# A change to a kernel

A Trainium2 kernel in raw Bass. Each change is traced through the code before it is run; then its result is given, and at the end why.

## The inputs

From the reference program:

~~~python
D_MODEL = 1024
BATCH = 1
SEQ = 512
DEPTH = 2
N_EVEN = (DEPTH + 1) // 2
N_ODD = DEPTH // 2
MEM_LEN = 256
XA_HEADS = 4
XA_HEAD_DIM = D_MODEL // XA_HEADS
POOL_W = D_MODEL // 2
POOL_WINDOWS = (2, 4, 8, 16)
N_POOL_GROUPS = len(POOL_WINDOWS)
POOL_GROUP = POOL_W // N_POOL_GROUPS
CONV_W = D_MODEL // 2
CONV_K = 31
MLA_HEADS = 16
QK_NOPE = 64
QK_ROPE = 32
V_HEAD = 64
Q_LORA = 384
KV_LORA = 256
ROPE_THETA = 10000.0
Q_BLOCK = 128
MLA_SCALE = 1.0 / math.sqrt(QK_NOPE + QK_ROPE)
D_FF = 2816
FFN_CONV_K = 3
EPS = 1e-6
NEG = -1e30
DEPTH_2 = 1
HEAD_DIM = 64
SB_HEADS = 8
SW_HEADS = 8
SW_KV_HEADS = 2
SB_WIDTH = SB_HEADS * HEAD_DIM
SW_WIDTH = SW_HEADS * HEAD_DIM
SW_KV_WIDTH = SW_KV_HEADS * HEAD_DIM
MIX_WIDTH = SB_WIDTH + SW_WIDTH
WINDOW = 128
BLOCK = 128
RMS_EPS = 1e-6
NEG_INF = -1e30
IN_SPLIT_SIZES = (SB_WIDTH, SB_WIDTH, SB_WIDTH, SB_WIDTH, SW_WIDTH, SW_KV_WIDTH, SW_KV_WIDTH, SW_WIDTH)
IN_WIDTH = 4 * SB_WIDTH + 2 * SW_WIDTH + 2 * SW_KV_WIDTH
def setup_inputs(seed=0):
    out = dict(first_inputs(seed))
    for name, value in second_inputs(seed + 1).items():
        if name != "x":
            out[name + "_2"] = value
    return out
def setup_inputs(seed=0):
    import zlib
    import numpy as np
    out = dict(_drawn_inputs(seed))
    spreads = {}
    factors = {'norm_mix_g': 7.031,
     'norm_xa_g': 8.0,
     'norm_mem_g': 8.0,
     'norm_ffn_g': 4.887,
     'ffn_conv_b': 8.0,
     'pool_scale': 8.0,
     'conv_dw_b': 8.0,
     'conv_ln_g': 8.0,
     'conv_ln_b': 8.0,
     'mla_q_norm_g': 8.0,
     'mla_kv_norm_g': 8.0,
     'final_norm_g': 2.717,
     'b_ada_2': 8.0,
     'norm_g_2': 8.0,
     'sinks_2': 64.0,
     'final_g_2': 27.961}
    for name, (base, spread) in spreads.items():
        noise = np.random.default_rng([zlib.crc32(name.encode()), seed]).standard_normal(out[name].shape)
        drawn = base * np.exp(spread * noise) if base else spread * noise
        out[name] = __import__('jax').numpy.asarray(drawn.astype(out[name].dtype))
    for name, factor in factors.items():
        out[name] = (out[name] * factor).astype(out[name].dtype)
    return out
~~~

## The kernel

This version passes the check below. Parts that the changes do not touch are left out, as marked.

~~~python
import concourse.bass as bass
from concourse import mybir
from contextlib import ExitStack
P = 128
D = 1024
T = 512
DT = D // P
MEM = 256
XH = 4
XHD = D // XH
FF = 2816
FT = FF // P
CK = 31
MH = 16
NOPE, ROPE, VD = 64, 32, 64
QL, KVL = 384, 256
QKD = NOPE + ROPE
MLA_SCALE = QKD ** -0.5
# ... lines 19 to 24 left out
NB = T // P
# ... lines 26 to 29 left out
FIRST, COUNT = {}, {}
NSLAB = 0
for _name, _count in STAGES:
    FIRST[_name], COUNT[_name] = NSLAB, _count
# ... lines 34 to 36 left out
def is_ada(n):
    return 0 <= n - FIRST["ada"] < COUNT["ada"]
TILES = {"ada": 0, "down0": 8, "down1": 8, "ukv": 24}
TILE0 = {}
_t = 0
for _name, _count in STAGES:
    TILE0[_name] = _t
# ... lines 44 to 50 stand in the diff
    NORM0[_name], NORMI[_name], NORMT[_name] = _t, _i, _count
    if _name not in POOLED:
        _t += _count
PROW = {"norm_mix_g": (0, 0), "norm_xa_g": (0, 16), "norm_mem_g": (0, 32), "norm_ffn_g": (0, 48),
# ... lines 55 to 73 left out
def build(nc, ins, out):
# ... lines 75 to 80 left out
    MUL, ADD, SUB, MAX = ALU.mult, ALU.add, ALU.subtract, ALU.max
    ctx = ExitStack()
    with ctx:
# ... lines 84 to 91 left out
        def sb(name, shape, dt=f32):
            here = top[0]
            top[0] += size(shape)
            return at(name, shape, here, dt)
        x = sb("x", [P, DT, T])
        h_hi = sb("h_hi", [P, DT, T], f32r)
        h_lo = sb("h_lo", [P, DT, T], f32r)
        raw = [sb(f"w_raw{i}", [P, SLAB]) for i in range(2)]
        w_hi = [sb(f"w_hi{i}", [P, SLAB], f32r) for i in range(2)]
        w_lo = [sb(f"w_lo{i}", [P, SLAB], f32r) for i in range(2)]
        memn = sb("memn", [P, DT, MEM])
        fb = [sb(f"fb{i}", [P, T]) for i in range(2)]
        sq = [sb(f"sq{i}", [P, T]) for i in range(2)]
        rstd = sb("rstd", [P, T])
# ... lines 106 to 112 stand in the diff
        gs2 = sb("gs2", [P, DT])
        eps = sb("eps", [P, 1])
# ... lines 115 to 120 stand in the diff
        esink = sb("esink", [P, 2, NB])
        arena = top[0]
        def area():
            here = [arena]
            def put(name, shape, dt=f32):
                o = here[0]
                here[0] += size(shape)
                return at(name, shape, o, dt)
            return put, here
        put, _ = area()
        x_nat = put("x_nat", [P, NB, D])
# ... lines 132 to 137 stand in the diff
        u_pad = put("u_pad", [P, 4, 16 + T])
        pool_a = put("pool_a", [P, 16 + T])
        pool_b = put("pool_b", [P, 16 + T])
        pooled = put("pooled", [P, T])
# ... lines 142 to 152 left out
        put, here = area()
# ... lines 154 to 157 left out
        put, here = area()
# ... lines 159 to 161 left out
        put, here = area()
        lk = put("mla_k", [P, MH, T])
        lv = put("mla_v", [P, NB, MH * VD])
        lq = put("mla_q", [P, 4, T])
# ... lines 166 to 168 left out
        lp = put("mla_p", [P, 2, 10 * P])
# ... lines 170 to 177 left out
        pos_i = put("pos_i", [P, T], i32)
# ... lines 179 to 183 left out
        put, here = area()
# ... lines 185 to 197 left out
        before = put("before", [P, P])
# ... lines 199 to 202 left out
        bank = [ctx.enter_context(nc.psum_tensor(f"bank{i}", [P, T], f32)) for i in range(8)]
        stat = bank[7]
        def sem(name):
            return ctx.enter_context(nc.semaphore(name))
        masks_ready = sem("masks_ready")
# ... lines 208 to 212 left out
        small_loaded = sem("small_loaded")
# ... lines 214 to 224 left out
        slab_half = sem("slab_half")
        tile_free = sem("tile_free")
# ... lines 227 to 229 left out
        stat_done = sem("stat_done")
        sqrt_done = sem("sqrt_done")
        scaled = sem("scaled")
        split_hi = sem("split_hi")
        split_lo = sem("split_lo")
# ... lines 235 to 237 left out
        fin_done = sem("fin_done")
# ... lines 239 to 276 left out
        g_lo_done = sem("g_lo_done")
        sin_done = sem("sin_done")
        pos_loaded = sem("pos_loaded")
# ... lines 280 to 285 stand in the diff
        lmax_done = sem("lmax_done")
        lexp_done = sem("lexp_done")
        lp_ready = sem("lp_ready")
# ... lines 289 to 322 left out
        def wait(eng, s, value):
            if value > 0:
                eng.wait_ge(s, value)
        def hold(eng, s, value):
            if isinstance(value, int):
                wait(eng, s, value)
# ... lines 329 to 331 left out
        def param(name, i=0):
            j, r = PROW[name]
            return prm[:, j, r + i:r + i + 1]
# ... lines 335 to 348 left out
        QOFF = [0, P, 3 * P, 6 * P]
# ... lines 350 to 374 left out
            return tile_free, TILE0["dq"] + i + 1 + (3 if name == "ckv" else 0)
        NORM_SRC = {"mem": (lambda i: memn[:, i, :], MEM, D), "cq": (lambda i: cq_raw[:, i, :], T, QL),
                    "ckv": (lambda i: ckv_raw[:, i, :], T, KVL)}
        for _n in NORM0:
            NORM_SRC.setdefault(_n, (lambda i: x[:, i, :], T, D))
        NORM_DST = {"cq": (cq_hi, cq_lo), "ckv": (ckv_hi, ckv_lo)}
        NORM_GAIN = {"mix0": ("norm_mix_g", 0), "mix1": ("norm_mix_g", 8), "xa0": ("norm_xa_g", 0),
                     "xa1": ("norm_xa_g", 8), "ffn0": ("norm_ffn_g", 0), "ffn1": ("norm_ffn_g", 8),
                     "cq": ("mla_q_norm_g", 0), "ckv": ("mla_kv_norm_g", 0), "final1": ("final_norm_g", 0),
# ... lines 384 to 394 stand in the diff
                    break
            s = n - FIRST[stage]
            def cols(w, start, width, rows=None):
                return w.rearrange("(k p) n -> p k n", p=P)[:, :, start:start + width], w.shape[0] // P, width
# ... lines 399 to 443 left out
        def _(sp):
# ... lines 445 to 447 left out
            def load(n):
                src, nk, width = slab_source(n)
# ... lines 450 to 454 left out
            def load_up(layer):
                n0 = FIRST[f"up{layer}"]
                w = ins["ffn_w_up"][layer].rearrange("(k p) (a s n) -> p a s k n", p=P, a=2, n=256)
                with sp.Fori(0, COUNT[f"up{layer}"] // 2) as it:
                    for u in range(2):
                        hold(sp, lo_done, 2 * it + (splits_before(n0 + u - 2) + 1))
                        src = w[:, 1 - u, bass.ds(it, 1)].rearrange("p s k n -> p (s k) n")
# ... lines 462 to 479 left out
        def _(pool):
# ... lines 481 to 483 left out
            pool.dma_start(sinks[:, :], ins["sinks_2"].broadcast_to([P, SWH])).then_inc(small_loaded, 16)
            pool.dma_start(rope_c[64:96, :], ins["rope_const"]).then_inc(small_loaded, 16)
            pool.dma_start(pw_raw[:, :, :], ins["pool_w"][0].rearrange("g c d -> c g d")).then_inc(poolw_loaded, 16)
            nc.gpsimd.memset(ident[:, :], 0.0).then_inc(iota_ready, 1)
            nc.gpsimd.memset(ones[:, :], 1.0).then_inc(masks_ready, 1)
            nc.gpsimd.memset(later[:, :], 0.0).then_inc(iota_ready, 1)
            nc.gpsimd.iota(iota_i[:, :], pattern=[[-1, 2 * P]], base=P, channel_multiplier=1).then_inc(iota_ready, 1)
            pool.wait_ge(iota_ready, 3)
            nc.gpsimd.affine_select(out=ident[:, :], in_=ident[:, :], compare_op=ALU.not_equal, fill=1.0, base=0,
                                    pattern=[[-1, P]], channel_multiplier=1).then_inc(masks_ready, 1)
            nc.gpsimd.affine_select(out=later[:, :], in_=later[:, :], compare_op=ALU.is_ge, fill=NEG, base=0,
                                    pattern=[[-1, P]], channel_multiplier=1).then_inc(masks_ready, 1)
# ... lines 496 to 500 left out
            nc.gpsimd.affine_select(out=relm[:, :], in_=relm[:, :], compare_op=ALU.is_gt, fill=-NEG, base=0,
                                    pattern=[[1, 2 * P]], channel_multiplier=-1).then_inc(masks_ready, 1)
# ... lines 503 to 505 left out
            nc.gpsimd.tensor_copy(inv16[:, :], iota_i[:, 0:16]).then_inc(masks_ready, 1)
            nc.gpsimd.memset(eps[:, :], EPS).then_inc(masks_ready, 1)
# ... lines 508 to 512 left out
            def link(ins_):
                step[0] += 1
                ins_.then_inc(pool_step, 1)
                pool.wait_ge(pool_step, step[0])
# ... lines 517 to 523 stand in the diff
                        link(nc.gpsimd.tensor_tensor(acc, src(i), src(i), MUL))
# ... lines 525 to 531 stand in the diff
            pool.wait_ge(stat_done, 1)
            pool.wait_ge(consts_done, 1)
            for g, w in enumerate(WINDOWS):
                pool.wait_ge(tile_free, TILE0["pc_in"] + 8 + g + 1)
                wait(pool, pooled_ready, g)
                src, n = u_pad[:, g, :], 1
                bufs = [pool_a, pool_b]
                while n < w:
                    dst = bufs[0]
                    link(nc.gpsimd.tensor_tensor(dst[:, 2 * n - 1:], src[:, 2 * n - 1:], src[:, n - 1:16 + T - n], ADD))
                    src, n = dst, 2 * n
                    bufs.reverse()
                dst = bufs[0]
                link(nc.gpsimd.tensor_scalar(dst[:, 16:], src[:, 16:], 1.0 / w, 1.0, MUL, MUL))
                link(nc.gpsimd.tensor_tensor(dst[:, 16:16 + w], src[:, 16:16 + w], inv16[:, 0:w], MUL))
                wait(pool, poollo_done, g)
                nc.gpsimd.tensor_tensor(pooled[:, :], dst[:, 16:], u_pad[:, g, 16:], SUB).then_inc(pooled_ready, 1)
            squares("xa0")
            squares("ffn0")
# ... lines 551 to 556 stand in the diff
                link(nc.gpsimd.tensor_tensor(lsh[h % 2][64:96, :], lsh[h % 2][64:96, :], r_sin[64:96, :], MUL))
                link(nc.gpsimd.tensor_tensor(q, q, r_cos[64:96, :], MUL))
                nc.gpsimd.tensor_tensor(q, q, lsh[h % 2][64:96, :], ADD).then_inc(q_ready, 1)
            squares("xa1")
            squares("ffn1")
            pool.wait_ge(tile_free, TILE0["down1"] + 8)
# ... lines 563 to 575 left out
        def _(pe):
            def mm(o, w, v, start, stop_, **kw):
                return nc.tensor.matmul(o, w, v, start=start, stop=stop_, **kw)
            def slab_tile(stage, n, tile, o, nk, weights, operand, ready=None, first=True, last=True, k0=0, inc=1,
                          inc_sem=None, shift=0, free=True):
# ... lines 581 to 592 left out
                m.then_inc(inc_sem or slab_half, inc)
# ... lines 594 to 607 left out
            def stat_sum(name):
                N = NORM_SRC[name][1]
                pe.wait_ge(squares_ready, POOLED.index(name) + 1)
                wait(pe, sqrt_done, NORMI[name])
                mm(stat[:, 0:N], ones[:, :], acc_of(name)[0][:, 0:N], True, True).then_inc(stat_done, 1)
            def norm_sums(name):
                _, N, _ = NORM_SRC[name]
                n0, nt = NORM0[name], NORMT[name]
                wait(pe, sqrt_done, NORMI[name])
                for i in range(nt):
                    pe.wait_ge(sq_done, n0 + i + 1)
                    mm(stat[:, 0:N], ones[:, :], sq[(n0 + i) % 2][:, 0:N], i == 0, i == nt - 1).then_inc(sum_done, 1)
# ... lines 620 to 736 left out
            def ffn(layer):
                up, down = f"up{layer}", f"down{layer}"
                def up_step(it, first=False):
                    for u in range(2):
                        slab(up, FIRST[up] + u, [(2 * u, 0, P), (2 * u + 1, P, P)], DT, 256, h_operand,
                             ready=(split_lo, SPLIT0[f"ffn{layer}"]) if first and u == 0 else None,
                             shift=4 * it, step=2 * it)
# ... lines 744 to 769 left out
            cross(0)
            for s, tiles in enumerate(([(0, 0, P), (1, P, P)], [(2, 0, P), (3, P, P)], [(4, 0, P), (5, 64, 96)])):
                slab("dq", FIRST["dq"] + s, tiles, DT, 256 if s < 2 else 160, h_operand,
# ... lines 773 to 780 stand in the diff
                wh, wl = view(w_hi[n % 2], 2, 1024), view(w_lo[n % 2], 2, 1024)
                for i in range(12):
                    tile = 12 * s + i
                    ready = (split_lo, SPLIT0["ckv"]) if tile == 0 else None
                    last = dict(inc=2) if i == 11 else dict(inc_sem=kv_tile)
                    b = bank[(TILE0["ukv"] + tile) % 4]
                    if i < 8:
                        c0 = i * P
# ... lines 789 to 794 stand in the diff
                        slab_tile("ukv", n, tile, b[:, :].rearrange("p (h c) -> p h c", c=VD), 2,
                                  lambda k: (ckv_hi[:, k, t * P:(t + 1) * P], ckv_lo[:, k, t * P:(t + 1) * P]),
                                  lambda k: (vh[:, k], vl[:, k]), **last)
            def queries(pair):
                n = FIRST["uq"] + pair
# ... lines 800 to 802 left out
                    slab_tile("uq", n, 2 * pair + j, bank[(TILE0["uq"] + 2 * pair + j) % 4][0:QKD, :], 3,
                              lambda k: (wh[:, k, j * QKD:(j + 1) * QKD], wl[:, k, j * QKD:(j + 1) * QKD]),
                              lambda k: (cq_hi[:, k, :], cq_lo[:, k, :]),
                              ready=(split_lo, SPLIT0["cq"]) if pair + j == 0 else None)
            def lq_place(kind, h, j):
                r = LQ_AT[(kind, h, j)]
                if r >= 3:
                    k, g, i = LQ_SEQ[r - 3]
                    pe.wait_ge(lexp_done if k == "S" else lt_done, 4 * g + i + 1)
                return bank[4 + r % 3]
            def scores(h):
                pe.wait_ge(q_ready, h + 1)
                for i in range(NB):
# ... lines 816 to 822 stand in the diff
                    for i in range(j, NB):
                        if j == 0:
                            pe.wait_ge(lp_ready, 4 * h + i + 1)
                        c0 = QOFF[i] + j * P
                        m = nc.tensor.transpose(o[:, (i - j) * P:(i - j + 1) * P], lp[:, h % 2, c0:c0 + P], ident[:, :])
                    m.then_inc(lt_ready, 1)
            def values(h):
                if h % 2 == 0:
                    wait(pe, lo_lo, h // 2)
                r0 = (h % 2) * VD
                for j in range(NB):
                    pe.wait_ge(lt_done, 4 * h + j + 1)
# ... lines 835 to 840 stand in the diff
            for h in range(MH + 1):
                if h < MH:
                    scores(h)
                    if h % 2 == 0 and h // 2 + 1 < MH // 2:
# ... lines 845 to 852 left out
            for s in range(13):
                n = FIRST["w_in"] + s
                if s in (4, 5):
                    pe.wait_ge(lo_done, splits_before(n) + 1)
                    wh, wl = view(w_hi[n % 2], DT, 256), view(w_lo[n % 2], DT, 256)
                    for j in range(2):
                        tile = 2 * s + j
                        b = bank[(TILE0["w_in"] + tile) % 4]
                        wait(pe, tile_free, free_before("w_in", tile))
# ... lines 862 to 868 left out
                        m.then_inc(slab_half, 1)
                elif s == 10:
# ... lines 871 to 875 left out
                    wait(pe, tile_free, free_before("w_in", 21))
# ... lines 877 to 965 left out
            pe.wait_ge(sqrt_done, len(NORMS))
            pe.wait_ge(tile_free, TILE0["w_out"] + 8)
            pe.wait_ge(wo_scaled, SWH)
            for t in range(NB):
                for half in range(2):
                    for d in range(4):
                        if t == 0:
                            pe.wait_ge(fin_done, 9 + 4 * half + d)
# ... lines 974 to 977 left out
        def _(act):
            def a(o, i, f, **kw):
                return nc.scalar.activation(o, i, f, **kw)
            def split(n, step=0):
                if isinstance(step, int) and (n + step >= NSLAB or is_ada(n + step)):
                    return
                last = n - 2 - (COUNT["ada"] if is_ada(n - 2) else 0)
                hold(act, raw_loaded[n % 2], 16 * (n // 2 + 1) + 8 * step)
                hold(act, slab_half, 2 * (last + 1) + 2 * step)
                a(w_hi[n % 2][:, :], raw[n % 2][:, :], ACT.Copy).then_inc(hi_done, 1)
            def norm_squares(name):
                src, N, width = NORM_SRC[name]
                n0, nt = NORM0[name], NORMT[name]
                for i in range(nt):
                    act.wait_ge(*norm_source(name, i))
                    wait(act, sum_done, n0 + i - 1)
                    a(sq[(n0 + i) % 2][:, 0:N], src(i), ACT.Square).then_inc(sq_done, 1)
                act.wait_ge(sum_done, n0 + nt)
                if RSTD_FREE[name]:
                    act.wait_ge(*RSTD_FREE[name])
                a(rstd[:, 0:N], stat[:, 0:N], ACT.Sqrt, scale=1.0 / width, bias=eps[:, :]).then_inc(sqrt_done, 1)
            def norm_hi(name):
                dst = NORM_DST.get(name, (h_hi, h_lo))[0]
                n0 = SPLIT0[name]
                for i in range(NORMT[name]):
                    act.wait_ge(scaled, SCALED0[name] + i + 1)
                    a(dst[:, i, :], fb[i % 2][:, :], ACT.Copy).then_inc(split_hi, 1)
            def root_of(name):
# ... lines 1006 to 1019 stand in the diff
                    a(m_hi[:, i, :], memn[:, i, :], ACT.Copy, scale=param("norm_mem_g", 8 * layer + i)).then_inc(mem_hi, 1)
            def splits(stage):
                for s in range(COUNT[stage]):
                    split(FIRST[stage] + s + 1)
# ... lines 1024 to 1029 left out
            act.wait_ge(masks_ready, 6)
# ... lines 1031 to 1033 left out
            for s in range(6):
                n = FIRST["pc_in"] + s
                split(n + 1)
                if s in (0, 2):
                    for j in range(2):
                        act.wait_ge(slab_half, 2 * n + 1 + j)
# ... lines 1040 to 1042 left out
                        a(sq[j][:, :], b[:, :], ACT.Sigmoid).then_inc(sig_done, 1)
                if s == 2:
                    root_of("mem")
                    act.wait_ge(poolw_loaded, 16)
                    a(pw_hi[:, :, :], pw_raw[:, :, :], ACT.Copy).then_inc(pwhi_done, 1)
                if s in (4, 5):
                    memory_hi(0, range(4 * (s - 4), 4 * (s - 3)))
            for s in range(8):
                split(FIRST["kv0"] + s + 1)
                if s % 2:
                    act.wait_ge(pooled_ready, s // 2 + 1)
                    a(pooled_hi[:, s // 2, :], pooled[:, :], ACT.Copy).then_inc(poolhi_done, 1)
            for g in range(4):
                act.wait_ge(ya_scaled, g + 1)
                a(h_hi[:, g, :], fb[g % 2][:, :], ACT.Copy).then_inc(ya_hi, 1)
# ... lines 1058 to 1069 left out
            for i in range(4):
                act.wait_ge(ln_norm, i + 1)
                a(cv[:, i, :], cv[:, i, :], ACT.Silu, scale=param("conv_ln_g", i),
                  bias=param("conv_ln_b", i)).then_inc(ln_silu, 1)
# ... lines 1074 to 1076 left out
            def cross(layer):
# ... lines 1078 to 1086 left out
                for h in range(XH + 1):
                    if h < XH:
                        for t in range(NB):
# ... lines 1090 to 1093 left out
                            a(xp[:, h % 2, t, :], b[:, (t % 2) * MEM:(t % 2 + 1) * MEM], ACT.Exp,
                              bias=nmax[:, h % 2, t:t + 1], accum_out=rsum[:, h % 2, t:t + 1]).then_inc(xexp_done, 1)
                    if h:
                        for d in range(2):
                            act.wait_ge(xo_ready, 8 * layer + 2 * (h - 1) + d + 1)
                            b = bank[4 + XA_AT[("O", h - 1, d)] % 4]
                            a(h_hi[:, 2 * (h - 1) + d, :], b[:, :], ACT.Copy).then_inc(xo_hi, 1)
# ... lines 1101 to 1104 left out
                def up_step(it, first=False):
# ... lines 1106 to 1109 left out
                    for j in range(2):
                        hold(act, tile_free, 4 * it + (tile + j + 1))
                        hold(act, g_lo_done, done + (j - 1))
                        a(fb[j][:, :], sq[j][:, :], ACT.Identity, scale=tap(layer, 2, j, 2 * it),
                          bias=conv_bias(layer, j, 2 * it)).then_inc(tap2, 1)
                    for j in range(2):
                        hold(act, taps_done, done + (j + 1))
                        a(fb[j][:, :], fb[j][:, :], ACT.Silu).then_inc(gate_silu, 1)
                    split(n + 2, 2 * it)
                    for j in range(2):
                        hold(act, tile_free, 4 * it + (tile + 2 + j + 1))
                        a(g_hi[:, bass.ds(2 * it + j, 1), :].rearrange("p a t -> p (a t)"), fb[j][:, :],
                          ACT.Copy).then_inc(g_hi_done, 1)
# ... lines 1123 to 1126 left out
                with act.Fori(0, 2) as it:
                    for s in range(6):
                        split(n + s + 1, 6 * it)
            cross(0)
            gain_hi("mix1")
            for s in range(3):
                split(FIRST["dq"] + s + 1)
                if s == 0:
                    root_of("mix1")
# ... lines 1136 to 1146 stand in the diff
                    for i in range(NB):
                        act.wait_ge(lmax_done, 4 * h + i + 1)
                        if h >= 2:
                            act.wait_ge(lt_ready, 4 * (h - 1))
                        b = bank[4 + LQ_AT[("S", h, i)] % 3]
# ... lines 1152 to 1157 stand in the diff
                    act.wait_ge(lo_ready, h)
                    a(h_hi[:, h // 2 - 1, :], stat[:, :], ACT.Copy).then_inc(lo_hi, 1)
            splits("mla_o")
            cross(1)
            norm_squares("final1")
            norm_squares("second")
            norm_hi("second")
# ... lines 1165 to 1173 left out
            for h in range(SBH):
                for j in range(NB - 1, -1, -1):
                    act.wait_ge(z_ready, 4 * h + NB - j)
                    wait(act, c_ready, 4 * h)
                    a(sp_T[:, j, j * P:], bank[4 * (h % 2) + j][:, 0:(NB - j) * P], ACT.Abs).then_inc(abs_done, 1)
                for j in range(NB - 1, -1, -1):
                    act.wait_ge(abs_done, 4 * h + NB - j)
                    v = sp_T[:, j, j * P:]
                    a(v, v, ACT.Exp, scale=-1.0).then_inc(exp_done, 1)
                for j in range(NB - 1, -1, -1):
                    act.wait_ge(exp_done, 4 * h + NB - j)
                    v = sp_T[:, j, j * P:]
                    a(v, v, ACT.Ln, bias=ones[:, 0:1]).then_inc(ln_done, 1)
                for j in range(NB - 1, -1, -1):
                    act.wait_ge(c_ready, 4 * h + NB - j)
                    wait(act, so_ready, h)
# ... lines 1190 to 1192 left out
                a(h_hi[r0:r0 + HD, h // 2, :], fb[h % 2][r0:r0 + HD, :], ACT.Copy).then_inc(so_hi, 1)
            for h in range(SWH + 1):
                if h < SWH:
                    act.wait_ge(wmax_done, h + 1)
                    for q in range(NB):
                        c0 = P if q == 0 else 0
                        v = wp[:, h % 2, q, c0:]
                        a(v, v, ACT.Exp, bias=nmax[:, h % 2, q:q + 1],
                          accum_out=rsum[:, h % 2, q:q + 1]).then_inc(wexp_done, 1)
                    a(esink[:, h % 2, :], nmax[:, h % 2, :], ACT.Exp, bias=sinks[:, h:h + 1]).then_inc(wexp_done, 1)
                if h:
# ... lines 1204 to 1206 left out
                    a(h_hi[r0:r0 + HD, 4 + e // 2, :], fb[e % 2][r0:r0 + HD, :], ACT.Copy).then_inc(wo_hi, 1)
            splits("w_out")
            norm_squares("final2")
            for t in range(NB):
                act.wait_ge(out_tr, 2 * t + 1)
                a(x_nat[:, t, 0:512], bank[2 * t][:, :], ACT.Copy).then_inc(out_copied_a, 1)
        @block.vector
        def _(dve):
            tt, ts, stt, cp = nc.vector.tensor_tensor, nc.vector.tensor_scalar, nc.vector.scalar_tensor_tensor, \
                nc.vector.tensor_copy
            step = [0]
            def link(ins_):
                step[0] += 1
                ins_.then_inc(dve_step, 1)
                dve.wait_ge(dve_step, step[0])
            def low(lo_, v, hi):
                return tt(lo_, v, hi.bitcast(f32), SUB)
            def split(n, step_=0):
                if isinstance(step_, int) and (n + step_ >= NSLAB or is_ada(n + step_)):
                    return
                dve.wait_ge(hi_done, splits_before(n) + 1 + step_)
                low(w_lo[n % 2][:, :], raw[n % 2][:, :], w_hi[n % 2][:, :]).then_inc(lo_done, 1)
            def splits(stage):
                for s in range(COUNT[stage]):
# ... lines 1231 to 1238 stand in the diff
                n0, nt = SPLIT0[name], NORMT[name]
                hi, lo_ = NORM_DST.get(name, (h_hi, h_lo))
                for i in range(nt + 1):
                    if i < nt:
                        wait(dve, split_lo, n0 + max(i - 1, 0))
                        if name == "second":
                            link(stt(fb[i % 2][:, :], src(i), gs2[:, i:i + 1], rstd[:, :], MUL, MUL))
                            ts(fb[i % 2][:, :], fb[i % 2][:, :], mod[:, i:i + 1], None, ADD).then_inc(scaled, 1)
                        else:
                            g, o = NORM_GAIN[name]
                            stt(fb[i % 2][:, :], src(i), param(g, o + i), rstd[:, :], MUL, MUL).then_inc(scaled, 1)
                    if i:
                        dve.wait_ge(split_hi, n0 + i)
                        low(lo_[:, i - 1, :], fb[(i - 1) % 2][:, :], hi[:, i - 1, :]).then_inc(split_lo, 1)
            def norm_in_place(name):
                root(name)
                g, o = NORM_GAIN[name]
                for i in range(8):
# ... lines 1257 to 1265 stand in the diff
                    stt(m_lo[:, i, :], memn[:, i, :], param("norm_mem_g", 8 * layer + i), m_hi[:, i, :].bitcast(f32),
                        MUL, SUB).then_inc(mem_lo, 1)
            def pre_copy(r):
                dve.wait_ge(pre_ready, r + 1)
                b = bank[4 + r % 4]
                if r < 4:
                    cp(prm[:, r, 0:PROWS[r]], b[:, 0:PROWS[r]]).then_inc(pre_done, 1)
                elif r < 4 + DT:
# ... lines 1274 to 1280 stand in the diff
            CONV = [(k, i) for pair in ((0, 1), (2, 3)) for k in range(CK) for i in pair]
            conv_at, n_conv = {}, 0
            for k, i in CONV:
                if k < CK - 1:
# ... lines 1285 to 1287 left out
            def conv(count):
                for _ in range(min(count, len(todo))):
                    k, i = todo.pop(0)
                    src, o, w = glu[:, i, k:k + T], cv[:, i, :], param("conv_dw_w", 4 * k + i)
# ... lines 1292 to 1298 left out
            for s in range(6):
                n = FIRST["pc_in"] + s
                split(n + 1)
                if s == 0:
                    for r in range(4 + DT, 4 + 2 * DT):
                        pre_copy(r)
                    dve.wait_ge(masks_ready, 5)
                    nc.vector.reciprocal(inv16[:, :], inv16[:, :]).then_inc(consts_done, 1)
                for j in range(2):
                    tile = 2 * s + j
                    b = bank[(T0 + tile) % 4]
                    if s in (1, 3):
                        dve.wait_ge(slab_half, 2 * n + 1 + j)
# ... lines 1312 to 1314 left out
                        tt(glu[:, s - 1 + j, CK - 1:], sq[j][:, :], b[:, :], MUL).then_inc(tile_free, 3 if j else 1)
                    elif s >= 4:
                        dve.wait_ge(slab_half, 2 * n + 1 + j)
                        cp(u_pad[:, 2 * (s - 4) + j, 16:], b[:, :]).then_inc(tile_free, 1)
# ... lines 1319 to 1385 left out
            def cross(layer):
# ... lines 1387 to 1430 left out
                def up_step(it, first=False):
# ... lines 1432 to 1435 left out
                    for j in range(2):
                        hold(dve, taps_done, done + (j - 1))
                        dve.wait_ge(slab_half, 4 * it + (2 * n + 1 + j))
                        tt(sq[j][:, :], bank[(tile + j) % 4][:, :], rstd[:, :], MUL).then_inc(tile_free, 1)
                    for j in range(2):
                        dve.wait_ge(tap2, done + (j + 1))
                        stt(fb[j][:, 1:], sq[j][:, :T - 1], tap(layer, 1, j, 2 * it), fb[j][:, 1:], MUL, ADD).then_inc(tap1, 1)
# ... lines 1443 to 1446 left out
                    for j in range(2):
                        dve.wait_ge(gate_silu, done + (j + 1))
                        tt(fb[j][:, :], fb[j][:, :], rstd[:, :], MUL).then_inc(silu_scaled, 1)
                    for j in range(2):
                        hold(dve, silu_scaled, done + (j + 1))
                        dve.wait_ge(slab_half, 4 * it + (2 * n + 3 + j))
                        tt(fb[j][:, :], fb[j][:, :], bank[(tile + 2 + j) % 4][:, :], MUL).then_inc(tile_free, 1)
# ... lines 1454 to 1462 left out
                with dve.Fori(0, 2) as it:
                    for s in range(6):
                        split(n + s + 1, 6 * it)
                        if s % 3 == 2:
                            for j in range(2):
                                i = 2 * (s // 3) + j
                                dve.wait_ge(slab_half, 12 * it + (2 * (n + s) + 1 + j))
                                v = x[:, bass.ds(4 * it + i, 1), :].rearrange("p a t -> p (a t)")
# ... lines 1471 to 1483 stand in the diff
                link(stt(o, t_, -PI2_A, c_, MUL, ADD))
                link(stt(o, t_, -PI2_B, o, MUL, ADD))
                link(stt(o, t_, -PI2_C, o, MUL, ADD))
                link(ts(o, o, shift * TWO_PI, 3.1415925, ADD, ALU.min))
                ts(o, o, -3.1415925, None, MAX).then_inc(angle_ready, 1)
                dve.wait_ge(angle_ready, 1 if shift == 0.0 else 2)
            T0 = TILE0["dq"]
            for s in range(3):
# ... lines 1492 to 1495 left out
                for j in range(2):
                    i = 2 * s + j
                    dve.wait_ge(slab_half, 2 * n + 1 + j)
                    b = bank[(T0 + i) % 4]
                    if i < 3:
                        tt(cq_raw[:, i, :], b[:, :], rstd[:, :], MUL).then_inc(tile_free, 1)
                    elif i < 5:
# ... lines 1503 to 1510 stand in the diff
            k_ = kpe_raw[rr, :]
            link(ts(s_, s_, rope_c[rr, 1:2], None, MUL))
            link(nc.vector.stream_shuffle(t_, k_, swap))
            link(tt(t_, t_, s_, MUL))
            link(tt(k_, k_, c_, MUL))
            link(tt(k_, k_, t_, ADD))
            cp(lk[rr, :, :], kpe_raw[rr, :].rearrange("p (a t) -> p a t", a=1).broadcast_to([32, MH, T]))\
                .then_inc(rope_ready, 1)
# ... lines 1519 to 1524 stand in the diff
                    else:
# ... lines 1526 to 1534 stand in the diff
                for j in range(2):
# ... lines 1536 to 1542 stand in the diff
                    nc.vector.stream_shuffle(lsh[h % 2][rr, :], lq[rr, h % 4, :], swap).then_inc(q_base, 1)
            queries(0)
            for h in range(MH + 1):
                e = h - 1
                if h < MH:
                    for i in range(NB):
# ... lines 1549 to 1554 stand in the diff
                        queries(h // 2 + 1)
                if h:
                    for j in range(NB):
                        dve.wait_ge(lt_ready, 4 * e + j + 1)
                        wait(dve, lo_ready, e)
                        n = (NB - j) * P
                        cp(lpT[:, KOFF[j]:KOFF[j] + n], bank[4 + LQ_AT[("T", e, j)] % 3][:, 0:n]).then_inc(lt_done, 1)
# ... lines 1562 to 1573 stand in the diff
            norm_apply("second")
            for s in range(13):
                n = FIRST["w_in"] + s
                split(n + 1)
                for j in range(2):
                    b = bank[(TILE0["w_in"] + 2 * s + j) % 4]
                    dve.wait_ge(slab_half, 2 * n + 1 + j)
# ... lines 1581 to 1602 left out
            for h in range(SBH):
                for j in range(NB - 1, -1, -1):
# ... lines 1605 to 1607 left out
                    tt(v[:, 0:P], v[:, 0:P], before[:, :], MUL).then_inc(sp_ready, 1)
# ... lines 1609 to 1611 left out
                tt(o, bank[4 * (h % 2) + 3][r0:r0 + HD, :], sg_T[r0:r0 + HD, h // 2, :], MUL).then_inc(so_scaled, 1)
                dve.wait_ge(so_hi, h + 1)
                low(h_lo[r0:r0 + HD, h // 2, :], o, h_hi[r0:r0 + HD, h // 2, :]).then_inc(so_lo, 1)
# ... lines 1615 to 1687 left out
~~~

## The check

Each version is built for the chip and then run in the instruction-level simulator with its race detector on. The run must end, and the outputs must be finite and agree with the reference within bounds. A version can fail by a data race, a semaphore race, a deadlock, NaN or inf, wrong values, a read of memory that it has not written, or a refusal by the build. The simulator fills memory that was never written with NaN and refuses most reads of bytes that still belong to an earlier tile.

## Change 1, to the kernel above

~~~diff
--- before.py
+++ after.py
@@ -44,7 +44,7 @@
     _t += TILES.get(_name, 2 * _count)
 NORMS = [("mix0", 8), ("mem", 8), ("xa0", 8), ("ffn0", 8), ("mix1", 8), ("ckv", 2), ("cq", 3), ("xa1", 8),
          ("ffn1", 8), ("final1", 8), ("second", 8), ("final2", 8)]
-POOLED = ["mem", "xa0", "ffn0", "mix1", "xa1", "ffn1"]
+POOLED = ["mem", "xa0", "ffn0", "mix1", "ckv", "cq", "xa1", "ffn1"]
 NORM0, NORMI, NORMT = {}, {}, {}
 _t = 0
 for _i, (_name, _count) in enumerate(NORMS):
@@ -106,7 +106,6 @@
         prm = sb("prm", [P, 4, P])
         ident = sb("ident", [P, P])
         ones = sb("ones", [P, P])
-        later = sb("later", [P, P])
         relm = sb("relm", [P, 2 * P])
         c_silu = sb("c_silu", [P, DT])
         mod = sb("mod", [P, 24])
@@ -115,6 +114,9 @@
         inv16 = sb("inv16", [P, 16])
         sinks = sb("sinks", [P, SWH])
         rope_c = sb("rope_const", [P, 2])
+        kv_col = sb("kv_col", [P, NB])
+        ident_b = sb("ident_b", [P, P], mybir.dt.bfloat16)
+        later_b = sb("later_b", [P, P], mybir.dt.bfloat16)
         nmax = sb("nmax", [P, 2, NB])
         rsum = sb("rsum", [P, 2, NB])
         rinv = sb("rinv", [P, 2, NB])
@@ -132,6 +134,7 @@
         mem_nat = put("mem_nat", [P, 2, D])
         prow = put("prow", [P, 4, P])
         iota_i = put("iota_i", [P, 2 * P], i32)
+        later = put("later", [P, P])
         put, here = area()
         glu = put("glu", [P, 4, CK - 1 + T])
         cv = put("cv", [P, 4, T])
@@ -280,6 +283,9 @@
         angle_ready = sem("angle_ready")
         rope_ready = sem("rope_ready")
         kv_tile = sem("kv_tile")
+        kv_cols = sem("kv_cols")
+        kv_col_sqrt = sem("kv_col_sqrt")
+        rinv_ready = sem("rinv_ready")
         q_base = sem("q_base")
         q_ready = sem("q_ready")
         ls_ready = sem("ls_ready")
@@ -384,11 +390,14 @@
                      "final2": ("final_g_2", 0)}
         BEFORE = {"xa0": "pc_out", "ffn0": "wo0", "mix1": "up0", "xa1": "mla_o", "ffn1": "wo1"}
         RSTD_FREE = {"mix0": None, "mem": (split_lo, 8), "xa0": (ln_norm, 4), "ffn0": (tile_free, TILE0["wq0"] + 8),
-                     "mix1": (tile_free, TILE0["down0"] + 1), "ckv": (tile_free, TILE0["dq"] + 6),
-                     "cq": (scaled, 8 + 2), "xa1": (scaled, 8 + 5), "ffn1": (tile_free, TILE0["wq1"] + 8),
-                     "final1": (tile_free, TILE0["down1"] + 1), "second": (fin_done, 8), "final2": (scaled, 8 + 5 + 8)}
+                     "mix1": (tile_free, TILE0["down0"] + 1), "ckv": (stat_done, POOLED.index("ckv") + 1),
+                     "cq": (tile_free, TILE0["dq"] + 6), "xa1": (tile_free, TILE0["uq"] + MH),
+                     "ffn1": (tile_free, TILE0["wq1"] + 8), "final1": (tile_free, TILE0["down1"] + 1),
+                     "second": (fin_done, 8), "final2": (scaled, 8 + 8)}
         def acc_of(name):
-            return (pool_a, pool_b) if name == "mem" else (sq[0], sq[1])
+            return {"mem": (pool_a, pool_b), "ckv": (fb[1], sq[1])}.get(name, (sq[0], sq[1]))
+        def root_to(name):
+            return fb[1] if name == "ckv" else rstd
         def slab_source(n):
             for stage, _ in STAGES:
                 if FIRST[stage] <= n < FIRST[stage] + COUNT[stage]:
@@ -517,7 +526,7 @@
             def squares(name):
                 src, N, _ = NORM_SRC[name]
                 acc, tmp = (b[:, 0:N] for b in acc_of(name))
-                for i in range(DT):
+                for i in range(NORMT[name]):
                     pool.wait_ge(*norm_source(name, i))
                     if i == 0:
                         wait(pool, stat_done, POOLED.index(name))
@@ -525,7 +534,7 @@
                         continue
                     link(nc.gpsimd.tensor_tensor(tmp, src(i), src(i), MUL))
                     m = nc.gpsimd.tensor_tensor(acc, acc, tmp, ADD)
-                    if i < DT - 1:
+                    if i < NORMT[name] - 1:
                         link(m)
                 m.then_inc(squares_ready, 1)
             squares("mem")
@@ -551,6 +560,8 @@
             squares("mix1")
             pool.wait_ge(tile_free, TILE0["down0"] + 8)
             pool.dma_start(pos_i[64:96, :], ins["positions"].broadcast_to([32, T])).then_inc(pos_loaded, 16)
+            squares("ckv")
+            squares("cq")
             for h in range(MH):
                 pool.wait_ge(q_base, h + 1)
                 q = lq[64:96, h % 4, :]
@@ -773,8 +784,6 @@
                      ready=(split_lo, SPLIT0["mix1"]) if s == 0 else None)
                 if s == 0:
                     stat_sum("mix1")
-            norm_sums("ckv")
-            norm_sums("cq")
             for s in range(2):
                 n = FIRST["ukv"] + s
                 pe.wait_ge(lo_done, splits_before(n) + 1)
@@ -789,6 +798,11 @@
                         slab_tile("ukv", n, tile, b[0:NOPE, :], 2,
                                   lambda k: (wh[:, k, c0:c0 + NOPE], wl[:, k, c0:c0 + NOPE]),
                                   lambda k: (ckv_hi[:, k, :], ckv_lo[:, k, :]), ready=ready, **last)
+                        if tile == 1:
+                            stat_sum("ckv")
+                            for t in range(NB):
+                                m = mm(bank[6][:, t:t + 1], fb[1][:, t * P:(t + 1) * P], ones[:, 0:1], True, True)
+                            m.then_inc(kv_cols, 1)
                     else:
                         t = i - 8
                         vh, vl = (v.rearrange("p k (h c) -> p k h c", c=P)[:, :, :, NOPE:] for v in (wh, wl))
@@ -816,7 +830,7 @@
                     o = lq_place("S", h, i)
                     n = (i + 1) * P
                     mm(o[:, 0:n], lq[0:QKD, h % 4, i * P:(i + 1) * P], lk[0:QKD, h, 0:n], True, False)
-                    mm(o[:, i * P:n], ident[:, :], later[:, :], False, True).then_inc(ls_ready, 1)
+                    mm(o[:, i * P:n], ident_b[:, :], later_b[:, :], False, True).then_inc(ls_ready, 1)
             def turn(h):
                 for j in range(NB):
                     o = lq_place("T", h, j)
@@ -835,6 +849,7 @@
                     m = mm(stat[r0:r0 + VD, j * P:], lv[:, j, h * VD:(h + 1) * VD], lpT[:, KOFF[j]:KOFF[j] + (NB - j) * P],
                            j == 0, j == NB - 1, skip_group_check=True)
                 m.then_inc(lo_ready, 1)
+            stat_sum("cq")
             queries(0)
             pe.wait_ge(tile_free, TILE0["uq"])
             pe.wait_ge(rope_ready, 1)
@@ -1006,14 +1021,18 @@
                 _, N, width = NORM_SRC[name]
                 act.wait_ge(stat_done, POOLED.index(name) + 1)
                 act.wait_ge(*RSTD_FREE[name])
-                a(rstd[:, 0:N], stat[:, 0:N], ACT.Sqrt, scale=1.0 / width, bias=eps[:, :]).then_inc(sqrt_done, 1)
+                if name == "ckv":
+                    act.wait_ge(kv_cols, 1)
+                    a(kv_col[:, :], bank[6][:, 0:NB], ACT.Sqrt, scale=1.0 / width, bias=eps[:, :]).then_inc(kv_col_sqrt, 1)
+                a(root_to(name)[:, 0:N], stat[:, 0:N], ACT.Sqrt, scale=1.0 / width, bias=eps[:, :]).then_inc(sqrt_done, 1)
             def gain_hi(name):
-                stage = BEFORE[name]
-                act.wait_ge(slab_half, 2 * (FIRST[stage] + COUNT[stage]))
+                if name in BEFORE:
+                    act.wait_ge(slab_half, 2 * (FIRST[BEFORE[name]] + COUNT[BEFORE[name]]))
                 g, o = NORM_GAIN[name]
-                for i in range(DT):
+                src, hi = NORM_SRC[name][0], NORM_DST.get(name, (h_hi, h_lo))[0]
+                for i in range(NORMT[name]):
                     act.wait_ge(*norm_source(name, i))
-                    a(h_hi[:, i, :], x[:, i, :], ACT.Copy, scale=param(g, o + i)).then_inc(split_hi, 1)
+                    a(hi[:, i, :], src(i), ACT.Copy, scale=param(g, o + i)).then_inc(split_hi, 1)
             def memory_hi(layer, tiles):
                 act.wait_ge(memn_done, 8)
                 for i in tiles:
@@ -1136,11 +1155,12 @@
             for i, (o, v) in enumerate(((r_sin, r_sin), (r_cos, r_cos))):
                 act.wait_ge(angle_ready, i + 1)
                 a(o[64:96, :], v[64:96, :], ACT.Sin).then_inc(sin_done, 1)
-            norm_squares("ckv")
-            norm_hi("ckv")
-            norm_squares("cq")
-            norm_hi("cq")
-            splits("ukv")
+            gain_hi("ckv")
+            gain_hi("cq")
+            split(FIRST["ukv"] + 1)
+            root_of("ckv")
+            split(FIRST["ukv"] + 2)
+            root_of("cq")
             split(FIRST["uq"] + 1)
             for h in range(MH + 1):
                 if h < MH:
@@ -1152,6 +1172,10 @@
                         n = (i + 1) * P
                         a(lp[:, h % 2, QOFF[i]:QOFF[i] + n], b[:, 0:n], ACT.Exp, bias=nmax[:, h % 2, i:i + 1],
                           accum_out=rsum[:, h % 2, i:i + 1]).then_inc(lexp_done, 1)
+                    act.wait_ge(rinv_ready, h + 1)
+                    for i in range(NB):
+                        v = lp[:, h % 2, QOFF[i]:QOFF[i] + (i + 1) * P]
+                        a(v, v, ACT.Copy, scale=rinv[:, h % 2, i:i + 1]).then_inc(lp_ready, 1)
                     if h % 2 == 0 and h // 2 + 2 <= MH // 2:
                         split(FIRST["uq"] + h // 2 + 2)
                 if h and h % 2 == 0:
@@ -1231,8 +1255,8 @@
                     split(FIRST[stage] + s + 1)
             def root(name):
                 dve.wait_ge(sqrt_done, NORMI[name] + 1)
-                N = NORM_SRC[name][1]
-                link(nc.vector.reciprocal(rstd[:, 0:N], rstd[:, 0:N]))
+                r = root_to(name)[:, 0:NORM_SRC[name][1]]
+                link(nc.vector.reciprocal(r, r))
             def norm_apply(name):
                 root(name)
                 src, N, _ = NORM_SRC[name]
@@ -1257,9 +1281,10 @@
                     stt(x[:, i, :], x[:, i, :], param(g, o + i), rstd[:, :], MUL, MUL).then_inc(fin_done, 1)
             def gain_low(name):
                 g, o = NORM_GAIN[name]
-                for i in range(DT):
+                src, (hi, lo_) = NORM_SRC[name][0], NORM_DST.get(name, (h_hi, h_lo))
+                for i in range(NORMT[name]):
                     dve.wait_ge(split_hi, SPLIT0[name] + i + 1)
-                    stt(h_lo[:, i, :], x[:, i, :], param(g, o + i), h_hi[:, i, :].bitcast(f32), MUL, SUB).then_inc(split_lo, 1)
+                    stt(lo_[:, i, :], src(i), param(g, o + i), hi[:, i, :].bitcast(f32), MUL, SUB).then_inc(split_lo, 1)
             def memory_low(layer, tiles):
                 for i in tiles:
                     dve.wait_ge(mem_hi, 8 * layer + i + 1)
@@ -1274,7 +1299,12 @@
                     cp(x[:, r - 4, :], b[:, :]).then_inc(pre_done, 1)
                 else:
                     cp(memn[:, r - 4 - DT, :], b[:, 0:MEM]).then_inc(pre_done, 1)
-            for r in range(4 + DT):
+            for r in range(4):
+                pre_copy(r)
+            dve.wait_ge(masks_ready, 5)
+            cp(ident_b[:, :], ident[:, :])
+            cp(later_b[:, :], later[:, :])
+            for r in range(4, 4 + DT):
                 pre_copy(r)
             split(0)
             norm_apply("mix0")
@@ -1471,13 +1501,14 @@
                                 tt(v, v, bank[(tile + i) % 4][:, :], ADD).then_inc(tile_free, 1)
             cross(0)
             gain_low("mix1")
-            dve.wait_ge(pos_loaded, 16)
-            dve.wait_ge(small_loaded, 32)
             rr = slice(64, 96)
             s_, c_, t_ = r_sin[rr, :], r_cos[rr, :], fb[0][rr, :]
-            link(cp(s_, pos_i[rr, :]))
-            link(ts(c_, s_, rope_c[rr, 0:1], None, MUL))
-            for o, shift in ((s_, 0.0), (c_, 0.25)):
+            def angles():
+                dve.wait_ge(pos_loaded, 16)
+                dve.wait_ge(small_loaded, 32)
+                link(cp(s_, pos_i[rr, :]))
+                link(ts(c_, s_, rope_c[rr, 0:1], None, MUL))
+            def reduce(o, shift):
                 link(ts(t_, c_, 1.0 / TWO_PI, shift, MUL, ADD))
                 link(ts(t_, t_, ROUNDER, None, ADD))
                 link(ts(t_, t_, -ROUNDER, None, ADD))
@@ -1503,8 +1534,13 @@
                         tt(ckv_raw[:, i - 3, :], b[:, :], rstd[:, :], MUL).then_inc(tile_free, 1)
                     else:
                         tt(kpe_raw[rr, :], b[rr, :], rstd[rr, :], MUL).then_inc(tile_free, 1)
-            norm_apply("ckv")
-            norm_apply("cq")
+                if s == 0:
+                    angles()
+                    reduce(s_, 0.0)
+                if s == 1:
+                    reduce(c_, 0.25)
+            gain_low("ckv")
+            gain_low("cq")
             swap = list(range(16, 32)) + list(range(16))
             dve.wait_ge(sin_done, 2)
             dve.wait_ge(tile_free, T0 + 6)
@@ -1519,6 +1555,9 @@
             for s in range(2):
                 n = FIRST["ukv"] + s
                 split(n + 1)
+                if s == 0:
+                    root("ckv")
+                    link(nc.vector.reciprocal(kv_col[:, :], kv_col[:, :]))
                 for i in range(12):
                     if i < 11:
                         dve.wait_ge(kv_tile, 11 * s + i + 1)
@@ -1526,9 +1565,11 @@
                         dve.wait_ge(slab_half, 2 * n + 2)
                     b = bank[(TILE0["ukv"] + 12 * s + i) % 4]
                     if i < 8:
-                        cp(lk[0:NOPE, 8 * s + i, :], b[0:NOPE, :]).then_inc(tile_free, 1)
+                        tt(lk[0:NOPE, 8 * s + i, :], b[0:NOPE, :], fb[1][0:NOPE, :], MUL).then_inc(tile_free, 1)
                     else:
-                        cp(lv[:, i - 8, 512 * s:512 * s + 512], b[:, :]).then_inc(tile_free, 1)
+                        ts(lv[:, i - 8, 512 * s:512 * s + 512], b[:, :], kv_col[:, i - 8:i - 7], None, MUL)\
+                            .then_inc(tile_free, 1)
+            root("cq")
             split(FIRST["uq"] + 1)
             def queries(pair):
                 n = FIRST["uq"] + pair
@@ -1536,7 +1577,7 @@
                     h = 2 * pair + j
                     dve.wait_ge(slab_half, 2 * n + 1 + j)
                     wait(dve, ls_ready, 4 * (h - 3))
-                    ts(lq[0:QKD, h % 4, :], bank[(TILE0["uq"] + h) % 4][0:QKD, :], MLA_SCALE, None, MUL)\
+                    stt(lq[0:QKD, h % 4, :], bank[(TILE0["uq"] + h) % 4][0:QKD, :], MLA_SCALE, rstd[0:QKD, :], MUL, MUL)\
                         .then_inc(tile_free, 1)
                     dve.wait_ge(tile_free, TILE0["uq"] + h + 1)
                     wait(dve, q_ready, h - 1)
@@ -1549,6 +1590,9 @@
                         dve.wait_ge(ls_ready, 4 * h + i + 1)
                         nc.vector.tensor_reduce(nmax[:, h % 2, i:i + 1], bank[4 + LQ_AT[("S", h, i)] % 3][:, 0:(i + 1) * P],
                                                 AX.X, MAX, negate=True).then_inc(lmax_done, 1)
+                    dve.wait_ge(lexp_done, 4 * h + 4)
+                    wait(dve, lp_ready, 4 * (h - 1))
+                    nc.vector.reciprocal(rinv[:, h % 2, :], rsum[:, h % 2, :]).then_inc(rinv_ready, 1)
                     if h % 2 == 0 and h // 2 + 2 <= MH // 2:
                         split(FIRST["uq"] + h // 2 + 2)
                     if h % 2 == 0 and h // 2 + 1 < MH // 2:
@@ -1562,12 +1606,6 @@
                     if e % 2:
                         dve.wait_ge(lo_hi, e // 2 + 1)
                         low(h_lo[:, e // 2, :], stat[:, :], h_hi[:, e // 2, :]).then_inc(lo_lo, 1)
-                if h < MH:
-                    dve.wait_ge(lexp_done, 4 * h + 4)
-                    link(nc.vector.reciprocal(rinv[:, h % 2, :], rsum[:, h % 2, :]))
-                    for i in range(NB):
-                        v = lp[:, h % 2, QOFF[i]:QOFF[i] + (i + 1) * P]
-                        ts(v, v, rinv[:, h % 2, i:i + 1], None, MUL).then_inc(lp_ready, 1)
             add_to_x("mla_o")
             cross(1)
             norm_in_place("final1")
~~~

### Trace

1. The diff, hunk by hunk.
- `POOLED` gains `ckv` (index 4) and `cq` (5); `xa1`, `ffn1` move to 6, 7.
- `later` moves into the first arena overlay; new `kv_col`, `ident_b`, `later_b`; semaphores `kv_cols`, `kv_col_sqrt`, `rinv_ready`.
- `RSTD_FREE` rewritten; `acc_of("ckv")` is `(fb[1], sq[1])`; `root_to("ckv")` is `fb[1]`.
- Pool: `squares` loops over `NORMT`; `squares("ckv")`, `squares("cq")` added.
- PE: two `norm_sums` removed; `stat_sum("ckv")` and four column matmuls into `bank[6]` after ukv tile 1; bf16 mask matmul; `stat_sum("cq")` before `queries(0)`.
- ACT: `root_of` writes `kv_col` and `fb[1]`; `gain_hi` generalised; rescaling of `lp` added.
- DVE: `root`, `gain_low` generalised; bf16 copies; `angles`/`reduce` moved into the dq loop; scaling by `fb[1]`, `kv_col`, `rstd` at evacuation; reciprocal into `rinv` moved up.

2. Counters. `NORMI`: mix1 4, ckv 5, cq 6, xa1 7. `stat_sum("ckv")` waits `squares_ready >= 5` and `sqrt_done >= 5` (root of mix1), and raises `stat_done` to 5. `stat_sum("cq")` waits `squares_ready >= 6`, `sqrt_done >= 6`. `scaled` now counts 8 for mix0 and 8 for `second`, which matches `(scaled, 8 + 8)`. `SPLIT0` and `SCALED0` are defined in lines left out.

3. Can ACT overwrite `fb[1]` while PE still reads the squares? PE reads `fb[1]` in `stat_sum("ckv")` and in the four `mm(bank[6][:, t:t + 1], fb[1][:, t * P:(t + 1) * P], ones[:, 0:1], True, True)`, t = 0..3, the last carrying `kv_cols`. The Trainium skill, "TensorE: Matmul & The Clock Gate", states that matmuls start and end in program order, so one increment covers all four. `act.wait_ge(kv_cols, 1)` precedes the Sqrt into `fb[1]`, which closes it. Each matmul has its start flag set and writes its own column once; cleared bits leave data alone, so columns 0..3 of `bank[6]` hold the sums over 128 partitions.

4. `acc_of("ckv")` against earlier users. Pool waits `tile_free >= TILE0["dq"] + 4` for i = 0 (i + 1 + 3) and `stat_done >= 4`. That wait covers the PE read of mix1's `sq[0]` and, since PE waited for `squares_ready` first, mix1's last use of `sq[1]` as `tmp`. `fb[1]` was last used in ffn0, ahead of `tile_free >= TILE0["down0"] + 8`. For `cq`, Pool writes `sq[0]` after `stat_done >= 5`; the column matmuls still in flight read `fb[1]` only. No overlap there.

5. Is there a cycle in the new order? ACT `root_of("ckv")` needs PE ukv tile 1. That tile needs `split_lo` from `gain_low("ckv")` and freed dq banks, all ahead of `root("ckv")` on DVE. DVE frees ukv tiles 0.. only after `root("ckv")`, and PE reaches `stat_sum` after tile 1, before needing them. ACT `split(FIRST["ukv"] + 2)` needs slab 0 finished, which needs DVE, whose `split(n + 1)` and root are already met. `root_of("cq")` needs `stat_sum("cq")`, issued before `queries(0)`; DVE `root("cq")` follows the ukv loop. Pool `squares("cq")` waits `stat_done >= 5`, then goes on to `q_base`. The chain runs forward.

6. Who orders the DVE read of `kv_col`? ACT writes it with `a(kv_col[:, :], bank[6][:, 0:NB], ACT.Sqrt, ...).then_inc(kv_col_sqrt, 1)`. On DVE:
`root("ckv")` does `dve.wait_ge(sqrt_done, 6)`, then the linked reciprocal of `fb[1]`, then `link(nc.vector.reciprocal(kv_col[:, :], kv_col[:, :]))`.
No printed line, in the kernel or the diff, waits on `kv_col_sqrt`; the name is new, so no left-out line can. The only wait is on `sqrt_done`, which rides on the next ACT instruction, the Sqrt into `fb[1]`.

7. Does completion of that second activation imply completion of the first? No wait stands between the two. The Trainium skill, "PSUM — Partial Sum Buffer", calls the ScalarE queue strict FIFO, a statement about the queue; it gives completion in order only for matmuls. "ScalarE: Activation LUTs" records that back-to-back activations overlap. For ScalarE completion order the Trainium skill does not say. The first activation has 4 columns and the second 512, so the first very likely lands earlier in time. The semaphore chain to DVE still passes through the second instruction alone. The passing code keeps one increment per activation that a consumer needs, as in `wexp_done` on each of five activations. The write of `kv_col` and the DVE read and overwrite are therefore not joined by any wait on the writer's own increment. This is a suspected race on SBUF, plus the read of `bank[6]`, whose later reuse by scores is likewise covered only through later ACT increments.

8. `later` in the overlay, and the bf16 copies. `masks_ready` has printed increments from `ones`, `ident`, `later`, `relm`, `inv16`, `eps`, six in all, and further lines are left out. `dve.wait_ge(masks_ready, 5)` is a constant the passing code uses before the `inv16` reciprocal, where `inv16` is the fifth printed increment; ACT waits for 6. So 5 relies on in-order counting on Pool for `ident` (second) and `later` (third), or on waits in the left-out lines 496 to 505. It cannot be closed fully here. The copies `cp(ident_b...)` and `cp(later_b...)` carry no increment. PE reads `ident_b`, `later_b` in `scores`, ordered only through later DVE increments such as `pre_done` and `tile_free`. The later writers of the overlay bytes under `later` are likewise tied only through later DVE increments. This is the same kind of gap as step 7, met earlier in program order, though many waits on DVE itself lie between. Values: 1.0 and 0 are exact in bf16, and `NEG` keeps its magnitude.

9. Moved angles. `angles()` runs after s = 0 and `reduce(c_, 0.25)` after s = 1. `reduce(s_, 0.0)` reads `c_` and ends in `dve.wait_ge(angle_ready, 1)` before `c_` is overwritten. `t_` is `fb[0]`, no longer used by ckv or cq. ACT reaches the Sin after `split(FIRST["dq"] + 3)`, which needs dq slab 1 consumed, and DVE frees tiles 0, 1 before `angles()`.

10. Softmax scale on ACT. For h = 0: DVE waits `lexp_done >= 4`, writes `rinv[:, 0]`; ACT waits `rinv_ready >= 1`, which follows all four exps, and scales in place. For h = 2: `lp_ready >= 4` covers head 0's reads of `rinv[:, 0]`, and ACT's exps overwrite `rsum[:, 0]` after its own wait on `rinv_ready >= 2`. For h = 15: `lexp_done >= 64`, `lp_ready >= 56`. `rstd` for xa1 is freed at `TILE0["uq"] + 16`, the last query scaling. These close.

11. Arithmetic. K columns are tokens, scaled by broadcast `fb[1]`; V rows are tokens, scaled by `kv_col[:, t]`; queries by `rstd`. The normalisation commutes with the projections, and width 256 matches `KVL`.

12. Weighing. No deadlock, count error or illegal operand follows from the printed lines. Two places lack a wait on the writer's own increment: the bf16 copies, buffered by many later waits, and `kv_col`, where `kv_col_sqrt` is raised and never awaited. The second is structural on every schedule and is the likeliest first failure, unless the detector credits in-order completion on ACT. The forecast is a data race.

Verdict before the run: it fails with a data race (chance of passing: 40 in 100).

### Result

The version passed the check.

## Why change 1 passed

A near version deadlocked:

~~~text
DeadlockException: Deadlock detected!
simulate(): machine quiescent with 29 timeline(s) still parked — deadlock:
  core 0 I-10525: parked on SemWait { wait: SyncWait { sync_type: semaphore, id: 118, ant_name: Some("hi_done"), wait_mode: sem_ge_imm, wait_value: Some(68), wait_reg: None }, receive_overhead_ns: 7 }
  core 0 I-288: parked on SemWait { wait: SyncWait { sync_type: semaphore, id: 119, ant_name: Some("lo_done"), wait_mode: sem_ge_imm, wait_value: Some(68), wait_reg: None }, receive_overhead_ns: 0 }
[cut]
~~~

From that version to this one:

~~~diff
--- before.py
+++ after.py
@@ -1591,11 +1591,11 @@
                         nc.vector.tensor_reduce(nmax[:, h % 2, i:i + 1], bank[4 + LQ_AT[("S", h, i)] % 3][:, 0:(i + 1) * P],
                                                 AX.X, MAX, negate=True).then_inc(lmax_done, 1)
+                    dve.wait_ge(lexp_done, 4 * h + 4)
+                    wait(dve, lp_ready, 4 * (h - 1))
+                    nc.vector.reciprocal(rinv[:, h % 2, :], rsum[:, h % 2, :]).then_inc(rinv_ready, 1)
                     if h % 2 == 0 and h // 2 + 2 <= MH // 2:
                         split(FIRST["uq"] + h // 2 + 2)
                     if h % 2 == 0 and h // 2 + 1 < MH // 2:
                         queries(h // 2 + 1)
-                    dve.wait_ge(lexp_done, 4 * h + 4)
-                    wait(dve, lp_ready, 4 * (h - 1))
-                    nc.vector.reciprocal(rinv[:, h % 2, :], rsum[:, h % 2, :]).then_inc(rinv_ready, 1)
                 if h:
                     for j in range(NB):
~~~

The tightest place is the new hand-off of `rinv` to ACT. ACT now runs `act.wait_ge(rinv_ready, h + 1)` and the four rescales before `split(FIRST["uq"] + h // 2 + 2)`, which raises `hi_done`. DVE's `split` of that slab opens with `dve.wait_ge(hi_done, splits_before(n) + 1 + step_)`. The rule comes from the code: each engine meets its waits in program order, so DVE must raise `rinv_ready` before it reaches that `split`.

This version does so. The reciprocal stands right after the `tensor_reduce` loop and needs only `lexp_done >= 4` at h = 0, which ACT raises ahead of its wait.

The near version has the reciprocal behind `split` and `queries`. At h = 0 ACT waits for `rinv_ready >= 1`, DVE waits for `hi_done`, and neither moves. The message shows I-10525 parked on `hi_done` 68, likely that DVE `split`, and I-288 parked on `lo_done` 68, likely a later slab load or PE wait. ACT's wait is not in the printed part. A chip would likely hang too (not run).

`kv_col` is read after `dve.wait_ge(sqrt_done, 6)`, raised by the activation that follows its writer. The race detector accepted that, which settles nothing about the chip; the Trainium skill states FIFO queues for ScalarE, not completion order.

The trace in hindsight. Step 7 went wrong: "The write of `kv_col` and the DVE read and overwrite are therefore not joined by any wait on the writer's own increment. This is a suspected race". It assumed that the detector requires the writer's own increment, and step 12 ranked that first. The printed passing code likely showed otherwise: `gain_low` reads tile i after `dve.wait_ge(split_hi, SPLIT0[name] + i + 1)`, a count shared by the successive activations of `gain_hi`, and that count names tile i only if ACT raises its increments in program order. Step 7 took one increment per activation as a sign against such order, but a shared count already rests on it. On PE, `mm(..., True, False)` carries no increment at all. For the chip the point was open, not a fault. The bf16 copies of step 8 stand in this passing version too, unflagged.

Step 10 checked the values of the `rinv` waits but never their place against `split` and `hi_done`; step 5 stopped its cycle search before the head loop. That order was the real risk, and both loops are printed. The counts in steps 2 and 10 recount correctly.

To carry over. When work moves from DVE to ACT inside a loop and adds a wait such as `rinv_ready`, list both engines' waits in program order for the first trip and check that each increment is issued before any wait of its own engine that can be met only after that increment, directly or through the other engine. After a compute write such as the activation here, a reader that waits only on the next compute instruction of the writer's engine was not flagged, so that alone does not make a race forecast.
